# Job schedule of the HGRN2 level steps, and the fused output projection for the HGRN2 and attention rows

A Trainium2 kernel in Tile, reviewed for correctness before it was run.

## The reference

~~~python
import math
import jax, jax.numpy as jnp
from jax import lax
import numpy as np
D_MODEL = 1024
BATCH = 1
SEQ = 512
DEPTH = 2
D_FF = 4 * D_MODEL
EPS = 1e-6
NEG_BIG = -1e30
M_HEADS = 4
M_DIM = D_MODEL // 16
M_WIDTH = M_HEADS * M_DIM
M_CONV = 4
M_CHUNK = 128
A_HEADS = 4
A_DIM = D_MODEL // 16
A_WIDTH = A_HEADS * 2 * A_DIM
ROT_DIM = A_DIM // 4
ROPE_THETA = 500000.0
Q_BLOCK = 128
H_HEADS = 4
H_DK = D_MODEL // 16
H_DV = D_MODEL // 16
H_WIDTH = H_HEADS * H_DV
H_CHUNK = 64
D_MIX = M_WIDTH + A_WIDTH + H_WIDTH
M_COLS = 4 * M_WIDTH + 2 * M_HEADS
A_COLS = 3 * A_WIDTH
H_COLS = 4 * H_WIDTH
D_IN = M_COLS + A_COLS + H_COLS
kernel_name = 'hymba_style_mlstm_diffattn_hgrn2'
def rmsnorm(x, g):
    xf = x.astype(jnp.float32)
    y = xf * lax.rsqrt(jnp.mean(xf * xf, axis=-1, keepdims=True) + EPS)
    return (y * g.astype(jnp.float32)).astype(x.dtype)
def causal_dwconv(x, w):
    K = w.shape[0]
    T = x.shape[1]
    xp = jnp.pad(x, ((0, 0), (K - 1, 0), (0, 0)))
    out = xp[:, 0:T] * w[0]
    for j in range(1, K):
        out = out + xp[:, j:j + T] * w[j]
    return out
def partial_rope(x, pos):
    half = ROT_DIM // 2
    inv = ROPE_THETA ** (-jnp.arange(half, dtype=jnp.float32) / half)
    ang = pos.astype(jnp.float32)[:, None] * inv[None, :]
    cos = jnp.cos(ang)[:, None, :]
    sin = jnp.sin(ang)[:, None, :]
    x1 = x[..., :half]
    x2 = x[..., half:ROT_DIM]
    r1 = x1 * cos - x2 * sin
    r2 = x2 * cos + x1 * sin
    return jnp.concatenate([r1, r2, x[..., ROT_DIM:]], axis=-1)
def to_chunks(a, L):
    B, H, T = a.shape[:3]
    a = a.reshape((B, H, T // L, L) + a.shape[3:])
    return jnp.moveaxis(a, 2, 0)
def from_chunks(a):
    a = jnp.moveaxis(a, 0, 2)
    B, H, NC, L = a.shape[:4]
    return a.reshape((B, H, NC * L) + a.shape[4:])
def mlstm_chunkwise(q, k, v, i_pre, f_pre):
    B, H, T, d = q.shape
    L = M_CHUNK
    k = k * (d ** -0.5)
    logf = jax.nn.log_sigmoid(f_pre)
    xs = (to_chunks(q, L), to_chunks(k, L), to_chunks(v, L), to_chunks(i_pre, L), to_chunks(logf, L))
    causal = jnp.tril(jnp.ones((L, L), dtype=bool))
    def step(carry, xs_c):
        C, n, m = carry
        qb, kb, vb, ib, fb = xs_c
        b = jnp.cumsum(fb, axis=-1)
        D = b[..., :, None] - b[..., None, :] + ib[..., None, :]
        D = jnp.where(causal, D, NEG_BIG)
        inter = b + m[..., None]
        m_t = jnp.maximum(jnp.max(D, axis=-1), inter)
        S = jnp.einsum('bhtd,bhsd->bhts', qb, kb) * jnp.exp(D - m_t[..., None])
        scale = jnp.exp(inter - m_t)
        num = jnp.einsum('bhts,bhsv->bhtv', S, vb) + scale[..., None] * jnp.einsum('bhvk,bhtk->bhtv', C, qb)
        den = jnp.sum(S, axis=-1) + scale * jnp.einsum('bhk,bhtk->bht', n, qb)
        h = num / jnp.maximum(jnp.abs(den), jnp.exp(-m_t))[..., None]
        bL = b[..., -1]
        g = bL[..., None] - b + ib
        m_new = jnp.maximum(bL + m, jnp.max(g, axis=-1))
        w_s = jnp.exp(g - m_new[..., None])
        decay = jnp.exp(bL + m - m_new)
        C_new = decay[..., None, None] * C + jnp.einsum('bhs,bhsv,bhsk->bhvk', w_s, vb, kb)
        n_new = decay[..., None] * n + jnp.einsum('bhs,bhsk->bhk', w_s, kb)
        return (C_new, n_new, m_new), h
    init = (jnp.zeros((B, H, d, d), jnp.float32), jnp.zeros((B, H, d), jnp.float32), jnp.zeros((B, H), jnp.float32))
    _, h = lax.scan(step, init, xs)
    return from_chunks(h)
def mlstm_mixer(q_pre, k_pre, v, o_pre, i_pre, f_pre, conv_w, gate_b, norm_g):
    B, T, _ = q_pre.shape
    f32 = jnp.float32
    qk = jax.nn.silu(causal_dwconv(jnp.concatenate([q_pre, k_pre], axis=-1).astype(f32), conv_w.astype(f32)))
    q, k = qk[..., :M_WIDTH], qk[..., M_WIDTH:]
    heads = lambda a: a.reshape(B, T, M_HEADS, M_DIM).transpose(0, 2, 1, 3)
    gb = gate_b.astype(f32)
    i_g = (i_pre.astype(f32) + gb[0]).transpose(0, 2, 1)
    f_g = (f_pre.astype(f32) + gb[1]).transpose(0, 2, 1)
    h = mlstm_chunkwise(heads(q), heads(k), heads(v.astype(f32)), i_g, f_g)
    h = rmsnorm(h.transpose(0, 2, 1, 3), norm_g)
    h = jax.nn.sigmoid(o_pre.astype(f32)).reshape(B, T, M_HEADS, M_DIM) * h
    return h.reshape(B, T, M_WIDTH)
def diff_attention(q, k, v, qn_g, kn_g, lam_vec, subln_g, lambda_init):
    B, T, _ = q.shape
    f32 = jnp.float32
    pos = jnp.arange(T)
    q = rmsnorm(q.astype(f32).reshape(B, T, A_HEADS, 2, A_DIM), qn_g)
    k = rmsnorm(k.astype(f32).reshape(B, T, A_HEADS, 2, A_DIM), kn_g)
    q = partial_rope(q.reshape(B, T, A_HEADS * 2, A_DIM), pos).reshape(B, T, A_HEADS, 2, A_DIM)
    k = partial_rope(k.reshape(B, T, A_HEADS * 2, A_DIM), pos).reshape(B, T, A_HEADS, 2, A_DIM)
    q = q * (A_DIM ** -0.5)
    v = v.astype(f32).reshape(B, T, A_HEADS, 2 * A_DIM).transpose(0, 2, 1, 3)
    kt = k.transpose(0, 2, 3, 1, 4)
    lv = lam_vec.astype(f32)
    lam = jnp.exp(jnp.sum(lv[0] * lv[1])) - jnp.exp(jnp.sum(lv[2] * lv[3])) + lambda_init
    NB = T // Q_BLOCK
    qb = q.reshape(B, NB, Q_BLOCK, A_HEADS, 2, A_DIM).transpose(1, 0, 3, 4, 2, 5)
    kpos = jnp.arange(T)
    def block(args):
        qi, bi = args
        s = jnp.einsum('bhcqd,bhckd->bhcqk', qi, kt)
        qpos = bi * Q_BLOCK + jnp.arange(Q_BLOCK)
        mask = qpos[:, None] >= kpos[None, :]
        p = jax.nn.softmax(jnp.where(mask, s, NEG_BIG), axis=-1)
        a = p[:, :, 0] - lam * p[:, :, 1]
        return jnp.einsum('bhqk,bhkv->bhqv', a, v)
    o = lax.map(block, (qb, jnp.arange(NB)))
    o = o.transpose(1, 0, 3, 2, 4).reshape(B, T, A_HEADS, 2 * A_DIM)
    o = rmsnorm(o, subln_g) * (1.0 - lambda_init)
    return o.reshape(B, T, A_WIDTH)
def hgrn2_chunkwise(q, logf, k, v):
    B, H, T, dk = q.shape
    dv = v.shape[-1]
    L = H_CHUNK
    xs = (to_chunks(q, L), to_chunks(logf, L), to_chunks(k, L), to_chunks(v, L))
    causal = jnp.tril(jnp.ones((L, L), dtype=bool))[..., None]
    def step(S, xs_c):
        qb, gb, kb, vb = xs_c
        Bc = jnp.cumsum(gb, axis=-2)
        diff = Bc[..., :, None, :] - Bc[..., None, :, :]
        decay = jnp.exp(jnp.where(causal, diff, NEG_BIG))
        A = jnp.einsum('bhtk,bhsk,bhtsk->bhts', qb, kb, decay)
        o = jnp.einsum('bhts,bhsv->bhtv', A, vb) + jnp.einsum('bhtk,bhkv->bhtv', qb * jnp.exp(Bc), S)
        BL = Bc[..., -1:, :]
        S_new = jnp.exp(BL[..., 0, :])[..., None] * S + jnp.einsum('bhsk,bhsv->bhkv', kb * jnp.exp(BL - Bc), vb)
        return S_new, o
    _, o = lax.scan(step, jnp.zeros((B, H, dk, dv), jnp.float32), xs)
    return from_chunks(o)
def hgrn2_mixer(q_pre, f_pre, i_pre, g_pre, lb, norm_g):
    B, T, _ = q_pre.shape
    f32 = jnp.float32
    heads = lambda a, dd: a.astype(f32).reshape(B, T, H_HEADS, dd).transpose(0, 2, 1, 3)
    q = jax.nn.silu(heads(q_pre, H_DK))
    fp = heads(f_pre, H_DK)
    lbh = lb.reshape(H_HEADS, 1, H_DK)
    f = lbh + (1.0 - lbh) * jax.nn.sigmoid(fp)
    logf = jnp.log(f)
    k = (1.0 - lbh) * jax.nn.sigmoid(-fp)
    v = heads(i_pre, H_DV)
    o = hgrn2_chunkwise(q, logf, k, v).transpose(0, 2, 1, 3)
    o = rmsnorm(o, norm_g) * jax.nn.silu(g_pre.astype(f32)).reshape(B, T, H_HEADS, H_DV)
    return o.reshape(B, T, H_WIDTH)
def setup_inputs(seed: int = 0) -> dict:
    key = jax.random.key(seed)
    ks = jax.random.split(key, 20)
    f32 = jnp.float32
    nrm = lambda k, shp, s: jax.random.normal(k, shp, f32) * s
    f_bias = jnp.broadcast_to(jnp.linspace(3.0, 6.0, M_HEADS, dtype=f32), (DEPTH, M_HEADS))
    mlstm_gate_b = jnp.stack([nrm(ks[4], (DEPTH, M_HEADS), 0.1), f_bias + nrm(ks[5], (DEPTH, M_HEADS), 0.1)], axis=1)
    return {
        'x': jax.random.normal(ks[0], (BATCH, SEQ, D_MODEL), f32),
        'norm1_g': 1.0 + nrm(ks[1], (DEPTH, D_MODEL), 0.02),
        'w_in': nrm(ks[2], (DEPTH, D_MODEL, D_IN), D_MODEL ** -0.5),
        'mlstm_conv_w': nrm(ks[3], (DEPTH, M_CONV, 2 * M_WIDTH), M_CONV ** -0.5),
        'mlstm_gate_b': mlstm_gate_b,
        'mlstm_norm_g': 1.0 + nrm(ks[6], (DEPTH, M_DIM), 0.02),
        'diff_q_norm_g': 1.0 + nrm(ks[7], (DEPTH, A_DIM), 0.02),
        'diff_k_norm_g': 1.0 + nrm(ks[8], (DEPTH, A_DIM), 0.02),
        'diff_lambda': nrm(ks[9], (DEPTH, 4, A_DIM), 0.1),
        'diff_subln_g': 1.0 + nrm(ks[10], (DEPTH, 2 * A_DIM), 0.02),
        'hgrn_lb_param': nrm(ks[11], (DEPTH, H_HEADS * H_DK), 1.0),
        'hgrn_norm_g': 1.0 + nrm(ks[12], (DEPTH, H_DV), 0.02),
        'w_out': nrm(ks[13], (DEPTH, D_MIX, D_MODEL), D_MIX ** -0.5),
        'norm2_g': 1.0 + nrm(ks[14], (DEPTH, D_MODEL), 0.02),
        'w_up': nrm(ks[15], (DEPTH, D_MODEL, D_FF), D_MODEL ** -0.5),
        'w_down': nrm(ks[16], (DEPTH, D_FF, D_MODEL), D_FF ** -0.5),
    }
def reference(x, norm1_g, w_in, mlstm_conv_w, mlstm_gate_b, mlstm_norm_g, diff_q_norm_g, diff_k_norm_g,
              diff_lambda, diff_subln_g, hgrn_lb_param, hgrn_norm_g, w_out, norm2_g, w_up, w_down):
    sm = jax.nn.softmax(hgrn_lb_param.astype(jnp.float32), axis=0)
    lower_bounds = jnp.cumsum(sm, axis=0) - sm[0]
    split_at = np.cumsum([M_WIDTH, M_WIDTH, M_WIDTH, M_WIDTH, M_HEADS, M_HEADS,
                          A_WIDTH, A_WIDTH, A_WIDTH,
                          H_WIDTH, H_WIDTH, H_WIDTH])
    for l in range(DEPTH):
        lambda_init = 0.8 - 0.6 * math.exp(-0.3 * l)
        h = rmsnorm(x, norm1_g[l])
        u = jnp.einsum('btd,de->bte', h, w_in[l])
        (mq, mk, mv, mo, mi, mf, aq, ak, av, hq, hf, hi, hg) = jnp.split(u, split_at, axis=-1)
        y_m = mlstm_mixer(mq, mk, mv, mo, mi, mf, mlstm_conv_w[l], mlstm_gate_b[l], mlstm_norm_g[l])
        y_a = diff_attention(aq, ak, av, diff_q_norm_g[l], diff_k_norm_g[l], diff_lambda[l], diff_subln_g[l], lambda_init)
        y_h = hgrn2_mixer(hq, hf, hi, hg, lower_bounds[l], hgrn_norm_g[l])
        mix = jnp.concatenate([y_m, y_a, y_h], axis=-1).astype(x.dtype)
        x = x + jnp.einsum('bte,ed->btd', mix, w_out[l])
        h2 = rmsnorm(x, norm2_g[l])
        a = jnp.square(jax.nn.relu(jnp.einsum('btd,df->btf', h2, w_up[l])))
        x = x + jnp.einsum('btf,fd->btd', a, w_down[l])
    return x
_drawn_inputs = setup_inputs
def setup_inputs(seed=0):
    import zlib
    import numpy as np
    out = dict(_drawn_inputs(seed))
    spreads = {}
    factors = {'mlstm_norm_g': 8.0,
     'diff_q_norm_g': 4.968,
     'diff_k_norm_g': 4.705,
     'diff_subln_g': 4.471,
     'hgrn_lb_param': 3.101,
     'hgrn_norm_g': 8.0}
    for name, (base, spread) in spreads.items():
        noise = np.random.default_rng([zlib.crc32(name.encode()), seed]).standard_normal(out[name].shape)
        drawn = base * np.exp(spread * noise) if base else spread * noise
        out[name] = __import__('jax').numpy.asarray(drawn.astype(out[name].dtype))
    for name, factor in factors.items():
        out[name] = (out[name] * factor).astype(out[name].dtype)
    return out
~~~

## The kernel before

This version passed the check below.

Parts that the change does not touch are left out, as marked.

~~~python
import math
from contextlib import ExitStack
import concourse.bass as bass
import concourse.tile as tile
from concourse import mybir
from concourse._compat import with_exitstack
F32 = mybir.dt.float32
F32R = mybir.dt.float32r
U8 = mybir.dt.uint8
AF = mybir.ActivationFunctionType
ALU = mybir.AluOpType
AX = mybir.AxisListType
P = 128
D = 1024
T = 512
NT = T // P
KT = D // P
DEPTH = 2
DFF = 4 * D
EPS = 1e-6
NEG = -1e30
LEVELS = (1, 2, 4, 8, 16, 32, 64)
C_IDENT, C_TRI, C_UM, C_NM, C_BO, C_COS, C_SIN = 0, 128, 256, 384, 896, 898, 930
C_N = 962
S4 = 1024
WP = 1056
WARM = 2
TOP = 1 << 24
ORDER = ("duduuduuduu", "uuduudududu", "uuuduuduudd")
RB = 3
COLS = dict(mq=0, mk=256, mv=512, mo=768, aq=1032, ak=1544, av=2056, hq=2568, hf=2824, hi=3080)
def const_arrays():
# ... lines 33 to 35 left out
    c[:, C_IDENT:C_IDENT + P] = np.eye(P)
    c[:, C_TRI:C_TRI + P] = r[:, None] <= r[None, :]
    c[:, C_UM:C_UM + P] = np.where(r[:, None] <= r[None, :], 0.0, -NEG)
    c[:, C_NM + 384:C_NM + 512] = np.where(r[None, :] <= r[:, None], 0.0, NEG)
    c[:64, C_BO] = 1.0
    c[64:, C_BO + 1] = 1.0
    half = 8
    inv = (np.float32(500000.0) ** (-np.arange(half, dtype=np.float32) / np.float32(half))).astype(np.float32)
    ang = (np.arange(T, dtype=np.float32)[:, None] * inv[None, :]).astype(np.float32)
    for base, f in ((C_COS, np.cos), (C_SIN, np.sin)):
        tab = f(ang.astype(np.float64)).astype(np.float32).reshape(NT, P, half)
        c[:, base:base + NT * half] = tab.transpose(1, 0, 2).reshape(P, NT * half)
    m = np.zeros((P, len(LEVELS), 64), np.float32)
    for li, n in enumerate(LEVELS):
        blk = np.arange(64) // n
        m[:, li] = ((r[:, None] // n) == 2 * blk[None, :])
    return c, m
@with_exitstack
def hybrid_kernel(ctx, tc, x, norm1_g, w_in, conv_w, gate_b, mlstm_g, qn_g, kn_g, lam_v, subln_g,
                  lb_param, hgrn_g, w_out, norm2_g, w_up, w_down, cst, msk, out):
    nc = tc.nc
    nc.scalar.preload_act_table_set('natural_log_exp_and_others')
    pool = ctx.enter_context(tc.tile_pool(name="main", bufs=1))
    pp = ctx.enter_context(tc.tile_pool(name="ps", bufs=1, space=bass.MemoryType.PSUM))
    uid = [0]
    def sb(shape, tag, dt=F32, bufs=1):
        uid[0] += 1
        return pool.tile(shape, dt, name=f"{tag}_{uid[0]}", tag=tag, bufs=bufs)
    def ps(tag):
        uid[0] += 1
        return pp.tile([P, 512], F32, name=f"p{tag}_{uid[0]}", tag=tag, bufs={"mm": 4, "hx": 1, "ax": 2, "pv": 1}[tag])
    act = nc.scalar.activation
    V = nc.vector
    mm = nc.tensor.matmul
    xs = [pool.tile([P, D], F32, name=f"x{i}", tag=f"x{i}") for i in range(NT)]
    cs = pool.tile([P, C_N], F32, name="cst", tag="cst")
    big = pool.tile([P, 9 * S4], F32, name="big", tag="big")
    mid = []
    def view(v, shape):
        if len(shape) == 1:
            return v
        names = "abcd"[:len(shape)]
        kw = {k: d for k, d in zip(names[1:], shape[1:])}
        return v.rearrange(f"p ({' '.join(names)}) -> p {' '.join(names)}", **kw)
    def slab(a, n, shape=None, off=0):
        area, a = (mid[-1], a - 7) if 7 <= a < 13 else (big, a - 6 if a >= 13 else a)
        return view(area[:, a * S4 + off:a * S4 + off + n], shape or (n,))
    def middle(dt=F32):
# ... lines 84 to 97 left out
    mk = pool.tile([P, len(LEVELS), 64], U8, name="msk", tag="msk")
# ... lines 99 to 103 left out
    sel = pool.tile([P, 4], F32R, name="sel", tag="sel")
    def bc(ap, n):
        return ap.unsqueeze(len(ap.shape)).broadcast_to(list(ap.shape) + [n])
    def rep(ap, n):
        return ap.unsqueeze(1).broadcast_to([ap.shape[0], n] + list(ap.shape[1:]))
    def flat(t):
        names = "abcd"[:len(t.shape) - 1]
        return t if len(names) == 1 else t.rearrange(f"p {' '.join(names)} -> p ({' '.join(names)})")
    def rsqrt_mean(ss, n, width):
        v = sb([P, width], f"rv{width}", bufs=4 - width // 8)
# ... lines 114 to 127 left out
    def load_params(l):
        R = 25
# ... lines 130 to 143 left out
        def finish():
# ... lines 145 to 157 left out
            for w in range(2):
# ... lines 159 to 163 left out
                V.tensor_mul(tb[:, 3], sin, rep(g1, NT))
                tabs.append(tb)
            V.tensor_mul(lv[:, 0], lv[:, 0], lv[:, 1])
            V.tensor_mul(lv[:, 1], lv[:, 2], lv[:, 3])
# ... lines 168 to 204 left out
    def block_panel(raw, fresh, add):
# ... lines 206 to 211 left out
        with tc.high_priority():
            if fresh is not None:
                nc.sync.dma_start(out=v3(raw), in_=rows(fresh))
            for b in add:
                nc.gpsimd.dma_start(out=v3(raw), in_=rows(b), accum_op=ALU.add)
            halves(hi, lo, raw, S4)
        return v3(hi), v3(lo)
    def panel(src, n, gain, prio=None, queue=nc.sync):
        w = src.shape[0] // P * n
        raw = sb([P, WP], "wraw", bufs=2)
# ... lines 222 to 225 left out
        with tc.high_priority(prio):
            queue.dma_start(out=v3(raw), in_=src.rearrange("(k p) n -> p k n", p=P))
            if gain is None:
                halves(hi, lo, raw, w)
            else:
                l, c0 = gain
                for k in range(w // n):
                    ch = slice(k * n, (k + 1) * n)
                    g = gcols[l][:, c0 + k:c0 + k + 1]
                    act(hi[:, ch], raw[:, ch], AF.Copy, scale=g)
                    V.scalar_tensor_tensor(lo[:, ch], raw[:, ch], g, hi[:, ch].bitcast(F32),
                                           op0=ALU.mult, op1=ALU.subtract)
        return v3(hi), v3(lo)
    def nat_mm(pt, n, sh, sl, wh, wl, kts, first, last):
        nk = len(kts)
        for j, (a, b) in enumerate(kts):
            mm(pt[:, :n], sh(a), wh[:, b], start=first and j == 0, stop=False)
            mm(pt[:, :n], sh(a), wl[:, b], start=False, stop=False)
            mm(pt[:, :n], sl(a), wh[:, b], start=False, stop=last and j == nk - 1)
    def t_mm(pt, wh, wl, c, hh, hl, tok, first, last):
        col = slice(c * P, (c + 1) * P)
        for k in range(4):
            mm(pt, wh[:, k, col], hh[:, k, tok], start=first and k == 0, stop=False)
            mm(pt, wh[:, k, col], hl[:, k, tok], start=False, stop=False)
            mm(pt, wl[:, k, col], hh[:, k, tok], start=False, stop=last and k == 3)
    def by_tok(t, i):
        return lambda k: t[k // 4][:, k % 4, i * P:(i + 1) * P]
    def by_tile(t, i):
        return lambda k: t[:, i, k]
    def mean_sq(i, ss, scratch, a):
        c = slice(a * 512, a * 512 + 512)
        act(scratch, xs[i][:, c], AF.Square, accum_out=ss[:, a:a + 1])
        if a == 0:
            return None
        v = sb([P, 1], "nv", bufs=4)
        V.tensor_scalar(v, ss[:, 0:1], ss[:, 1:2], 1.0 / D, op0=ALU.add, op1=ALU.mult)
        V.tensor_scalar(v, v, EPS, 0.0, op0=ALU.add, op1=ALU.add)
        return v
    def rsqrt(y, v):
# ... lines 265 to 269 left out
        V.tensor_mul(y, y, t)
    def split_T(i, hh, hl, a, z=None):
        pt = ps("ax")
        for k in range(4):
# ... lines 274 to 277 left out
        V.tensor_sub(hl[a][:, :, i * P:(i + 1) * P], pv, dh.bitcast(F32))
        if z is not None:
            nc.scalar.copy(z[:, a * 4:(a + 1) * 4, i * P:(i + 1) * P], pv)
    def hgrn_levels(st):
        q, f, k = st["q"], st["f"], st["k"]
        DG = slab(0, 2 * S4, (2, 8, P))
# ... lines 284 to 292 left out
        def ends(m, w):
            return flat(E[m]).rearrange("p (b w) -> p b w", w=2)[:, :, w]
        def pads(n):
            for g in range(2):
                rw = slice(g * 64, g * 64 + 64)
                nc.scalar.copy(qts[n % 2][rw, g].rearrange("p (b m) -> p b m", m=LEVELS[n]), half(q, 1, LEVELS[n])[rw])
        def first():
            for b in range(2):
                nc.gpsimd.memset(qts[b][64:128, 0], 0.0)
                nc.gpsimd.memset(qts[b][0:64, 1], 0.0)
            qk = slab(7, S4, (2, T))
            V.tensor_mul(qk, q, k)
            V.tensor_mul(q, q, f)
            pads(0)
            dp = ps("hx")
            for p in range(2):
                for j in range(NT):
                    c = (p * 4 + j) * 2
                    mm(dp[:, c:c + 2], qk[:, p, j * P:(j + 1) * P], bones, start=True, stop=True)
            dd = sb([P, 2, 8], "mgt")
            V.tensor_copy(flat(dd), dp[:, 0:16])
            for p in range(2):
                V.tensor_mul(DG[:, p], rep(ident, 8), bc(dd[:, p], P))
            for m in LEVELS:
                V.tensor_mul(flat(E[2 * m]), ends(m, 0), ends(m, 1))
        def level(n):
            def go():
                m = LEVELS[n]
                for p in range(2):
                    pt = ps(("hx", "ax")[p])
                    for j in range(NT):
                        mm(pt[:, j * P:(j + 1) * P], k[:, p, j * P:(j + 1) * P],
                           qts[n % 2][:, :, p * 256 + j * 64:p * 256 + (j + 1) * 64], start=True, stop=True)
                    dst = DG[:, p].rearrange("p r (b w m) -> p r b w m", w=2, m=m)[:, :, :, 1]
                    V.copy_predicated(dst, rep(mk[:, n].rearrange("p (b m) -> p b m", m=m), 8),
                                      pt.rearrange("p (r b m) -> p r b m", r=8, m=m))
                for t, w in ((q, 1), (k, 0)):
                    V.tensor_mul(half(t, w, m), half(t, w, m), bc(ends(m, 1 - w), m))
                if n + 1 < len(LEVELS):
                    pads(n + 1)
            return go
        kT = [slab(2, 512, (4, P), off=512 * a) for a in range(2)]
        k0, q3 = (slab(3, 2 * P, (2, P), off=2 * P * a) for a in range(2))
        def far():
            for p in range(2):
                V.tensor_scalar(k0[:, p], k[:, p, 0:P], E[P][:, p, 1:2], 0.0, op0=ALU.mult, op1=ALU.add)
                V.tensor_scalar(q3[:, p], q[:, p, 3 * P:], E[P][:, p, 2:3], 0.0, op0=ALU.mult, op1=ALU.add)
            for a in range(2):
                pt = ps(("hx", "ax")[a])
                for p in range(2):
                    tiles = (k[:, p, 0:P], k[:, p, 2 * P:3 * P]) if a == 0 else (k0[:, p], k[:, p, P:2 * P])
                    for i, t in enumerate(tiles):
                        nc.tensor.transpose(pt[:, (2 * p + i) * P:(2 * p + i + 1) * P], t, ident)
                nc.scalar.copy(flat(kT[a]), pt)
        st["blocks"] = DG, kT, q3
        first()
        steps.extend([level(n) for n in range(len(LEVELS))] + [far])
    def hgrn_out(st, mixH):
        DG, (k128, k256), q3 = st["blocks"]
        q, v, sg = st["q"], st["hv"], st["sg"]
        states = slab(4, 768, (6, P))
        nc.gpsimd.memset(states, 0.0)
        for n, base in ((4, 0), (2, 4)):
            pt = ps("hx")
            for b in range(n):
                p = b // (n // 2)
                cv = slice(p * P, (p + 1) * P)
                dst = pt[:, b * P:(b + 1) * P]
                if n == 4:
                    mm(dst, k128[:, b], v[:, 2 * (b % 2), cv], start=True, stop=True)
                else:
                    for i in range(2):
                        mm(dst, k256[:, 2 * p + i], v[:, i, cv], start=i == 0, stop=i == 1)
            for g in range(2):
                rw = slice(g * 64, g * 64 + 64)
                src = pt[rw, 0:n * P].rearrange("p (b e) -> p b e", e=P)[:, :, rw]
                (nc.scalar.copy, V.tensor_copy)[g](states[rw, base:base + n, rw], src)
        ss = sb([P, NT, 4], "hss")
        sq = view(st["yd"][:, 0:S4], (NT, 256))
        for j in range(NT):
            po = ps("hx")
            for p in range(2):
                both = po[:, p * P:(p + 1) * P]
                parts = []
                if j % 2:
                    parts.append((q[:, p, j * P:(j + 1) * P], states[:, 2 * p + j // 2]))
                if j >= 2:
                    parts.append((q[:, p, 2 * P:3 * P] if j == 2 else q3[:, p], states[:, 4 + p]))
                for n, (a, b) in enumerate(parts):
                    mm(both, a, b, start=n == 0, stop=False)
                for h in (2 * p, 2 * p + 1):
                    mm(po[:, h * 64:(h + 1) * 64], DG[:, p, 2 * j + h % 2], v[:, j, h * 64:(h + 1) * 64],
                       start=not parts, stop=not parts or h % 2 == 1)
            act(sq[:, j], po[:, 0:256], AF.Square)
            nc.scalar.copy(mixH[:, j], po[:, 0:256])
            V.tensor_reduce(out=ss[:, j], in_=sq[:, j].rearrange("p (h d) -> p h d", d=64), axis=AX.X, op=ALU.add)
        y = rsqrt_mean(flat(ss), 64, 16)
        mv = flat(mixH).rearrange("p (g d) -> p g d", d=64)
        V.tensor_mul(mv, mv, bc(y, 64))
        V.tensor_mul(mixH, mixH, sg)
    def mlstm_gates(st):
        gt = st["gt"]
        ig = gt[:, :, 0:4]
        fg = gt[:, :, 4:8]
        t1 = sb([P, NT, 4], "mg1")
        t2 = sb([P, NT, 4], "mg2")
        lf = sb([P, NT, 4], "mlf")
        V.tensor_scalar(t1, fg, -1.0, 0.0, op0=ALU.mult, op1=ALU.add)
        V.tensor_max(t1, t1, fg)
        act(t1, t1, AF.Exp, scale=-1.0)
        act(lf, t1, AF.Ln, bias=1.0)
        V.tensor_scalar(t2, t1, 1.0, -1.0, op0=ALU.add, op1=ALU.add)
# ... lines 405 to 415 left out
        F = sb([P, NT, 4], "mF")
# ... lines 417 to 429 left out
        M = rows[cur]
# ... lines 431 to 449 left out
    def mlstm_conv(st, prm):
        raw, cv = st["raw"], st["cv"]
        w = prm["pc"]
        for c in range(4):
# ... lines 454 to 461 left out
            if c < 2:
                V.tensor_mul(cv[:, c], cv[:, c], raw[:, c])
            else:
                V.scalar_tensor_tensor(cv[:, c], cv[:, c], 0.125, raw[:, c], op0=ALU.mult, op1=ALU.mult)
        kz = st["kz"]
# ... lines 467 to 469 left out
    def mlstm(st, gs, mixM, done):
# ... lines 471 to 474 left out
        C = slab(7, 260, (2, 130))
        far = slab(7, 520, (2, 2, 2, 65), off=260)
        nc.gpsimd.memset(C, 0.0)
        pt = ps("ax")
# ... lines 479 to 493 left out
        for t in range(2):
            pt = ps("hx")
            for i in range(2):
                mm(pt[:, i * 130:(i + 1) * 130], cv[:, t, (2 + i) * P:(3 + i) * P], C[:, t], start=True, stop=True)
            V.tensor_mul(far[:, t], pt[:, 0:260].rearrange("p (i g e) -> p i g e", i=2, g=2),
                         bc(we[:, 1, :, 2 * t:2 * t + 2], 65))
        off = (0, 256, 384, 640)
        ss = sb([P, NT, 4], "mss")
        for h in range(4):
# ... lines 503 to 507 left out
            PT = slab(0, 768, off=768 * (h % 2))
# ... lines 509 to 520 left out
            for i in range(NT):
                j0 = i // 2 * 2
                for j in range(j0, i + 1):
                    mm(pv[:, i], PT[:, off[j] + (i - j) * P:off[j] + (i - j + 1) * P], vx[:, j, h],
                       start=j == j0, stop=j == i)
            V.tensor_add(pv[:, 2:4], pv[:, 2:4], far[:, t, :, g])
            den = sb([P, NT], "mden", bufs=2)
            mh = mixM[:, :, h * 64:(h + 1) * 64]
            sq = slab(2, 256, (NT, 64), off=512 + 256 * (h % 2))
            with tc.high_priority(TOP if h == 3 else None):
                V.tensor_copy(den, pv[:, :, 64])
                V.scalar_tensor_tensor(den, den, -1.0, den, op0=ALU.mult, op1=ALU.max)
# ... lines 533 to 564 left out
    def attention(st, prm):
# ... lines 566 to 593 left out
        def values(i, h):
# ... lines 595 to 610 left out
            if h < 3:
                return None
            on = slab(14, 512, (4, P), off=512)
            pv = po.rearrange("p (h d) -> p h d", h=4)
# ... lines 615 to 621 left out
            V.tensor_mul(on, on, bc(y, P))
            return lambda: mix_T(flat(on), 4, st["mA"][0][:, i], st["mA"][1][:, i], prm["pc"][:, 20:21], "ax")
        units = [(i, h) for i in range(NT) for h in range(4)]
        q_turn(0, 0)
        scores(*units[0])
        q_turn(0, 1)
        mixed = None
        for u, unit in enumerate(units):
            if u + 1 < len(units):
                scores(*units[u + 1])
                i, h = units[u + 1]
# ... lines 633 to 637 left out
            mixed = turn
        late.append(mixed)
    def mix_T(src, nb, dh, dl, gcol, tag="hx"):
        tp = ps(tag)
# ... lines 642 to 645 left out
        V.scalar_tensor_tensor(dl, tv, gcol, dh.bitcast(F32), op0=ALU.mult, op1=ALU.subtract)
    jobs = []
    prms = {}
    layers = []
    late = []
    steps = []
    def add_layer(l):
        S = {}
        layers.append(S)
        tags = [("h0", "h1", "h2", "h3"), ("ya", "yb", "yc", "yd")]
        HT, YT = tags[l % 2], tags[1 - l % 2]
        Y = dict(zip(("ya", "yb", "yc", "yd"), YT))
# ... lines 658 to 681 left out
        def start(l=l):
            if l == 0:
                for n, f in enumerate(S["norm1"]):
                    for i in range(NT):
                        for c in range(0, D, 512):
                            if n == 0:
                                f(i, slice(c, c + 512))
                            else:
                                late.append(lambda f=f, i=i, c=c: f(i, slice(c, c + 512)))
            if l == 0:
                prms[0] = prms[0]()
            S["prm"] = prms[l]
            late.append(rows_R)
            for y in ("ya", "yb", "yc", "yd"):
                S[y] = pair(Y[y])
            mid.append(middle())
            for n, y, a in (("q", "ya", 0), ("f", "ya", 1), ("k", "yb", 1)):
                S[n] = view(S[y][:, a * S4:(a + 1) * S4], (2, T))
# ... lines 700 to 712 left out
        def mix_operands(name, tags, nk):
            if len(tags) == 1:
                t = pair(tags[0], F32R)
                S[name] = [view(t[:, a * S4:(a + 1) * S4], (NT, nk, P)) for a in (0, 1)]
            else:
                S[name] = [view(pair(t, F32R), (NT, nk, P)) for t in tags]
        def nat_group(c0, n, evac, first=None, after=None):
            pts = {}
            npan = KT * n // 1024 if n == 512 else 2
            kk = KT // npan
            for a in range(npan):
                def go(w, a=a):
                    if a == 0 and first:
                        first()
                    for i in range(NT):
                        if a == 0:
                            pts[i] = ps("mm")
                        nat_mm(pts[i], n, by_tok(S["hh"], i), by_tok(S["hl"], i), *w,
                               [(a * kk + k, k) for k in range(kk)], a == 0, a == npan - 1)
                        if a == npan - 1:
                            evac(pts[i], i)
                    if a == npan - 1 and after:
                        after()
                jobs.append((w_in[l, a * kk * P:(a + 1) * kk * P, c0:c0 + n], n, (l, a * kk), go))
        def t_group(w, g0, c0, hs, evac, halves=1, after=None):
            pts = {}
            for a in range(2):
                def go(wt, a=a):
                    hh, hl = hs()
                    for th in range(halves):
# ... lines 743 to 750 left out
                    if a == 1 and after:
                        after()
                jobs.append((w[l, a * 512:(a + 1) * 512, c0:c0 + 256], 256, (l, g0 + 4 * a), go))
        def t_panel(c0, evac, after=None):
            t_group(w_in, 0, c0, lambda: (S["hh"], S["hl"]), evac, 1, after)
        def ev_hihg(pt, i):
            with tc.high_priority():
# ... lines 758 to 761 left out
        def ev_hq(pt, c, _):
            if l == 0 and c == 0:
                V.tensor_add(sel, ident[:, 0:4], ident[:, 32:36])
                mf = slab(13, len(LEVELS) * 64, (len(LEVELS), 64))
                nc.sync.dma_start(out=mf, in_=msk)
                V.tensor_copy(mk, mf)
# ... lines 768 to 788 left out
        def ev_mv(pt, i):
# ... lines 790 to 792 left out
            if i == NT - 1:
# ... lines 794 to 796 left out
                mlstm(S, S["gs"], S["mixM"],
                      lambda t: mix_T(S["mixM"][:, t], 2, S["mM"][0][:, t], S["mM"][1][:, t], pc[:, 16:17], ("hx", "ax")[t % 2]))
        def mix_H():
            mix_operands("mH", (YT[0],), 2)
            for t in range(NT):
                mix_T(S["mixH"][:, t], 2, S["mH"][0][:, t], S["mH"][1][:, t], S["prm"]["pc"][:, 17:18])
        def ev_mqk(base):
            def f(pt, c, _):
# ... lines 805 to 807 left out
        def ev_ak(pt, i):
            raw = sb([P, 8, 64], "r2", bufs=RB)
            qk_tile(pt, i, S["r"][:, i:i + 1], S["prm"]["tabs"][1], raw)
            late.append(lambda: k_turn(raw, S["kT"][:, :, i * P:(i + 1) * P], S["prm"]["pc"][:, 19:20]))
        def ev_aq(pt, i):
            qk_tile(pt, i, S["r"][:, i:i + 1], S["prm"]["tabs"][0], S["q_nat"][:, i])
            if i == NT - 1:
                mix_operands("mA", (YT[1], "mA"), 4)
                attention(S, S["prm"])
        def ev_av(pt, i):
            with tc.high_priority():
                act(S["av"][:, i], pt, AF.Copy, scale=S["r"][:, i:i + 1])
        nat_group(COLS["ak"], 512, ev_ak, start)
        t_panel(COLS["hq"], ev_hq)
        t_panel(COLS["hf"], ev_hf, lambda: hgrn_levels(S))
        nat_group(COLS["av"], 512, ev_av)
        nat_group(COLS["aq"], 512, ev_aq)
        nat_group(COLS["mo"], 264, ev_mo, first_mo)
        nat_group(COLS["hi"], 512, ev_hihg, None, lambda: hgrn_out(S, S["mixH"]))
        t_panel(COLS["mq"], ev_mqk(0), mix_H)
        t_panel(COLS["mk"], ev_mqk(2), lambda: mlstm_conv(S, S["prm"]))
        nat_group(COLS["mv"], 256, ev_mv)
        def nat_rows(w, r0, st, done):
            held = []
            def go(wt):
                held.append(wt)
                if len(held) < 2:
                    return
                for i in range(NT):
                    hi, lo = st(i)
                    for hf in range(2):
                        cols = slice(hf * 512, hf * 512 + 512)
                        pt = ps("mm")
                        nat_mm(pt, 512, hi, lo, *held[hf], [(0, 0), (1, 1)], True, True)
                        with tc.high_priority():
                            V.tensor_add(xs[i][:, cols], xs[i][:, cols], pt)
                        done(i, cols)
            for c0 in (0, 512):
                jobs.append((w[l, r0:r0 + 256, c0:c0 + 512], 512, None, go))
        def nat_pair(w, r0, nk, st, n, add, done):
            kk = 1024 // n
            for c0 in range(0, D, n):
                pts = {}
                for a in range(0, nk, kk):
                    def go(wt, a=a, c0=c0, pts=pts):
                        for i in range(NT):
                            hi, lo = st(i)
                            for hf in range(n // 512):
                                cw = slice(hf * 512, hf * 512 + 512)
                                if a == 0:
                                    pts[i, hf] = ps("mm")
                                nat_mm(pts[i, hf], 512, hi, lo, wt[0][:, :, cw], wt[1][:, :, cw],
                                       [(a + k, k) for k in range(kk)], a == 0, a + kk == nk)
                                if a + kk == nk:
                                    cols = slice(c0 + hf * 512, c0 + hf * 512 + 512)
                                    with tc.high_priority():
                                        add(i, cols, pts[i, hf])
                                    done(i, cols)
                    jobs.append((w[l, r0 + a * P:r0 + (a + kk) * P, c0:c0 + n], n, None, go))
        def add_rows(i, cols, pt):
            V.tensor_add(xs[i][:, cols], xs[i][:, cols], pt)
        def add_scaled(i, cols, pt):
            V.scalar_tensor_tensor(xs[i][:, cols], pt, S["r2"][:, i:i + 1], xs[i][:, cols], op0=ALU.mult, op1=ALU.add)
        def norm2(i, cols):
            if i == 0 and cols.start == 0:
                ys = [view(pair(y, F32R), (4, T)) for y in YT]
                S["h2"] = ys[0:2], ys[2:4]
                S["z"] = slab(2, 4 * S4, (KT, T))
                S["ss"] = sb([P, NT, 2], "nss", bufs=2)
                S["r2"] = sb([P, NT], "nr", bufs=2)
                S["r"] = sb([P, NT], "nnr", bufs=2)
            a = cols.start // 512
            with tc.high_priority():
                split_T(i, *S["h2"], a, S["z"])
            v = mean_sq(i, S["ss"][:, i], slab(13, 512, off=512 * a), a)
            if a == 1:
                V.reciprocal(S["r2"][:, i:i + 1], v)
                rsqrt(S["r"][:, i:i + 1], v)
                if i == NT - 1:
                    steps.extend(blocks())
        def blocks():
            z = S["z"]
            b11, b12 = z[:, 0:4, 0:256], z[:, 0:4, 256:]
            b21, b22 = z[:, 4:8, 0:256], z[:, 4:8, 256:]
            x = slab(6, S4, (4, 256))
            F = S["F"] = {}
            def put(name, src, place):
                if place == 4:
                    S["mid"] = middle(F32R)
                t = pair(YT[place], F32R) if place < 4 else S["mid"][:, (place - 4) * 2 * S4:(place - 3) * 2 * S4]
                hi, lo = (view(t[:, a * S4:(a + 1) * S4], (4, 256)) for a in (0, 1))
                for k in (0, 2):
                    nc.scalar.copy(hi[:, k:k + 2], src[:, k:k + 2])
                    V.tensor_sub(lo[:, k:k + 2], src[:, k:k + 2], hi[:, k:k + 2].bitcast(F32))
                F[name] = hi, lo
            def scale(k0):
                if k0 == 0:
                    rows_R()
                for k in range(k0, k0 + 4):
                    V.scalar_tensor_tensor(z[:, k], z[:, k], gcols[l][:, KT + k:KT + k + 1], S["R"],
                                           op0=ALU.mult, op1=ALU.mult)
            def s2():
                put("b11", b11, 4)
                V.tensor_sub(x, b11, b12)
            def s3():
                put("t1", x, 5)
                V.tensor_sub(b12, b12, b22)
            def s5():
                put("t3", b12, 1)
            def s6():
                V.tensor_add(x, x, b22)
                put("t2", x, 6)
            def s8():
                V.tensor_sub(x, b21, x)
                put("t4", x, 2)
            return [lambda: scale(0), lambda: scale(4), s2, s3, lambda: put("b21", b21, 0), s5, s6, s8,
                    lambda: put("b22", b22, 3)]
        def none(i, cols):
            pass
        def st_of(name):
            return lambda i: (by_tile(S[name][0], i), by_tile(S[name][1], i))
        nat_pair(w_out, 768, 2, st_of("mH"), 512, add_rows, none)
        nat_pair(w_out, 256, 4, st_of("mA"), 512, add_rows, none)
        nat_rows(w_out, 0, st_of("mM"), norm2)
        NG = DFF // 512
        def relu2(src, r, q, ah, al):
            act(r, src, AF.Relu)
            act(q, r, AF.Square)
            nc.scalar.copy(ah, q)
            V.tensor_sub(al, q, ah.bitcast(F32))
        def up_first():
            def ev(base):
                def f(pt, c, tok):
                    if base + c == 0 and tok.start == 0:
                        S["ah"] = [sb([P, 4, T], y, F32R) for y in HT[0:2]]
                        S["al"] = [sb([P, 4, T], y, F32R) for y in HT[2:4]]
                    relu2(pt, slab(0, T, off=T * c)[:, tok], slab(1, T, off=T * c)[:, tok],
                          S["ah"][0][:, base + c, tok], S["al"][0][:, base + c, tok])
                return f
            for a in range(2):
                t_group(w_up, KT, a * 256, lambda: S["h2"], ev(2 * a), 2)
        def up_group(g):
            c0 = g * 512
            w = {(i, j): w_up[l, (j - 1) * 512:j * 512, c0 + (i - 1) * 256:c0 + i * 256]
                 for i in (1, 2) for j in (1, 2)}
            st = {}
            tmp = [slab(13 + n // 2, 512, off=512 * (n % 2)) for n in range(4)]
            def raw(tag):
                if "raw_" + tag not in S:
                    S["raw_" + tag] = pair(tag)
                return S["raw_" + tag][:, g % 2 * S4:(g % 2 + 1) * S4]
            def in_ring():
                return sb([P, WP], "wraw", bufs=2)
            def product(wt, name, tag):
                pt = ps(tag)
                wh, wl = wt
                hh, hl = S["F"][name]
                for c in range(2):
                    col = slice(c * P, (c + 1) * P)
                    dst = pt[:, c * 256:(c + 1) * 256]
                    for k in range(4):
                        mm(dst, wh[:, k, col], hh[:, k], start=k == 0, stop=False)
                        mm(dst, wh[:, k, col], hl[:, k], start=False, stop=False)
                        mm(dst, wl[:, k, col], hh[:, k], start=False, stop=k == 3)
                return pt
            def put(src, i, j):
                n = 2 * i + j
                tok = slice(j * 256, (j + 1) * 256)
                def two(v):
                    return v.rearrange("p (c t) -> p c t", c=2)
                relu2(two(src), two(slab(0, 512, off=512 * (n % 2))), two(slab(1, 512, off=512 * (n % 2))),
                      S["ah"][g % 2][:, 2 * i:2 * i + 2, tok], S["al"][g % 2][:, 2 * i:2 * i + 2, tok])
            def p1(wt):
                nc.scalar.copy(tmp[0], product(wt, "b11", "hx"))
            def p5(wt):
                st["5"] = product(wt, "t1", "ax")
            def p2(wt):
                V.tensor_add(tmp[3], product(wt, "b21", "pv"), tmp[0])
# ... lines 986 to 1000 left out
            def p3(wt):
                V.tensor_add(tmp[3], product(wt, "b22", "ax"), tmp[3])
                put(tmp[3], 0, 1)
            return [((lambda: block_panel(raw("mA"), w[1, 1], [])), p1),
                    ((lambda: block_panel(raw("kT"), w[2, 1], [w[2, 2]])), p5),
                    ((lambda: block_panel(in_ring(), w[1, 2], [])), p2),
                    ((lambda: block_panel(raw("mA"), None, [w[2, 1]])), p7),
                    ((lambda: block_panel(raw("kT"), None, [w[1, 1]])), p6),
                    ((lambda: block_panel(in_ring(), w[2, 2], [])), p4),
                    ((lambda: block_panel(raw("kT"), None, [w[1, 2]])), p3)]
        def down_group(g):
            def st(i):
                return tuple((lambda k, t=t[g % 2]: t[:, k, i * P:(i + 1) * P]) for t in (S["ah"], S["al"]))
            def done(i, cols):
                if g < NG - 1:
                    return
                if l + 1 < DEPTH:
                    for f in layers[l + 1]["norm1"]:
                        f(i, cols)
                else:
                    nc.sync.dma_start(out=out[0, i * P:(i + 1) * P, cols], in_=xs[i][:, cols])
            nat_pair(w_down, g * 512, 4, st, 512, add_rows if g else add_scaled, done)
        up_first()
        for g in range(NG):
            n = len(jobs)
            down_group(g)
            if g + 1 < NG:
                down = jobs[n:]
                del jobs[n:]
                up = [(prep, None, None, go) for prep, go in up_group(g + 1)]
                for s in ORDER[min(g, 1) if g + 2 < NG else 2]:
                    jobs.append((up if s == "u" else down).pop(0))
    for l in range(DEPTH):
        add_layer(l)
    AHEAD = 2
    pend = []
    load_gains(0)
    for n in range(AHEAD):
        pend.append(panel(*jobs[n][:3], 0, (nc.scalar, nc.sync)[n]))
        load_x(n + 1)
    load_x(3)
    prms[0] = load_params(0)
    nc.sync.dma_start(out=cs[:, P:], in_=cst[:, P:])
    for n, job in enumerate(jobs):
        if n + AHEAD < len(jobs):
            src, w, gain, _ = jobs[n + AHEAD]
            pend.append(src() if callable(src) else panel(src, w, gain))
        due = len(late)
        job[3](pend.pop(0))
        for f in late[:due]:
            f()
        del late[:due]
        if steps:
            steps.pop(0)()
_INS = ['x', 'norm1_g', 'w_in', 'mlstm_conv_w', 'mlstm_gate_b', 'mlstm_norm_g', 'diff_q_norm_g', 'diff_k_norm_g',
        'diff_lambda', 'diff_subln_g', 'hgrn_lb_param', 'hgrn_norm_g', 'w_out', 'norm2_g', 'w_up', 'w_down']
_OUTS = [((1, 512, 1024), 'float32')]
def kernel(**inputs):
# ... lines 1059 to 1067 left out
    for name, val in full.items():
        a = _np.ascontiguousarray(val)
        arrays[f"in_{name}_dram"] = a
        args.append(nc.dram_tensor(f"in_{name}_dram", a.shape, _mybir.dt.from_np(a.dtype), kind="ExternalInput").ap())
    for i, (shape, dtype) in enumerate(_OUTS):
        dt = _mybir.dt.from_np(_np.dtype(dtype))
        args.append(nc.dram_tensor(f"out_{i}_dram", shape, dt, kind="ExternalOutput").ap())
    with _tile.TileContext(nc) as tc:
        hybrid_kernel(tc, *args)
    r = _run(nc, [arrays], core_ids=[0])
    got = tuple(r.results[0][f"out_{i}_dram"] for i in range(len(_OUTS)))
    return got[0]
~~~

## The change

The change spreads the HGRN2 setup work more evenly. `first()` no longer runs inside the last `hf` job but becomes the first entry of `steps`, so one step follows each projection job. It also merges the two `w_out` passes for the HGRN2 rows and the attention rows into one PSUM accumulation over six K tiles. The residual `xs` is then added once per column block instead of twice, which saves VectorE work on PSUM.

~~~diff
--- before.py
+++ after.py
@@ -344,10 +344,9 @@
                     for i, t in enumerate(tiles):
                         nc.tensor.transpose(pt[:, (2 * p + i) * P:(2 * p + i + 1) * P], t, ident)
                 nc.scalar.copy(flat(kT[a]), pt)
         st["blocks"] = DG, kT, q3
-        first()
-        steps.extend([level(n) for n in range(len(LEVELS))] + [far])
+        steps.extend([first] + [level(n) for n in range(len(LEVELS))] + [far])
     def hgrn_out(st, mixH):
         DG, (k128, k256), q3 = st["blocks"]
         q, v, sg = st["q"], st["hv"], st["sg"]
         states = slab(4, 768, (6, P))
@@ -862,9 +861,10 @@
                                     cols = slice(c0 + hf * 512, c0 + hf * 512 + 512)
                                     with tc.high_priority():
                                         add(i, cols, pts[i, hf])
                                     done(i, cols)
-                    jobs.append((w[l, r0 + a * P:r0 + (a + kk) * P, c0:c0 + n], n, None, go))
+                    r = r0[a // kk] if isinstance(r0, tuple) else r0 + a * P
+                    jobs.append((w[l, r:r + kk * P, c0:c0 + n], n, None, go))
         def add_rows(i, cols, pt):
             V.tensor_add(xs[i][:, cols], xs[i][:, cols], pt)
         def add_scaled(i, cols, pt):
             V.scalar_tensor_tensor(xs[i][:, cols], pt, S["r2"][:, i:i + 1], xs[i][:, cols], op0=ALU.mult, op1=ALU.add)
@@ -925,10 +925,12 @@
         def none(i, cols):
             pass
         def st_of(name):
             return lambda i: (by_tile(S[name][0], i), by_tile(S[name][1], i))
-        nat_pair(w_out, 768, 2, st_of("mH"), 512, add_rows, none)
-        nat_pair(w_out, 256, 4, st_of("mA"), 512, add_rows, none)
+        def st_HA(i):
+            H, A = st_of("mH")(i), st_of("mA")(i)
+            return tuple((lambda k, h=h, a=a: h(k) if k < 2 else a(k - 2)) for h, a in zip(H, A))
+        nat_pair(w_out, (768, 256, 512), 6, st_HA, 512, add_rows, none)
         nat_rows(w_out, 0, st_of("mM"), norm2)
         NG = DFF // 512
         def relu2(src, r, q, ah, al):
             act(r, src, AF.Relu)
~~~

## The check

The check is the build for the chip, then a run in the instruction-level simulator with its race detector on. The run must end, and the outputs must be finite and agree with the reference within bounds. The ways it can end:

A. it passes
B. a data race: two accesses to the same memory (SBUF, PSUM or DRAM) that nothing orders, a PSUM bank conflict among them
C. a semaphore race: a wait that different increments can meet, or an increment or clear that is not ordered with a wait and can change what the wait sees
D. deadlock or hang: instructions wait on each other for ever, whether the build finds the cycle, the simulator stops, or the run times out
E. NaN or inf turns up in an output or on the way
F. wrong values: finite, but they differ from the reference by more than the check allows
G. a read of memory that was never written or still holds another tile's data, or an access out of bounds
H. the build refuses the kernel: no space, an operand or instruction that the hardware rules do not allow, or a check of the builder such as low-precision accumulation
I. the chip stops the program with an error

## The review, before the run

**The step shift, least trusted.** The main loop runs `job[3](...)`, then the due `late` entries, then one `steps.pop(0)()`. `hgrn_levels` is called in the second `hf` job. After it come four `av` jobs and four `aq` jobs, because `npan = KT * n // 1024` is 8·512/1024 = 4.

- Before: level 0 ran after hf1, levels 1–4 after av0–av3, levels 5 and 6 after aq0 and aq1, and `far` after aq2.
- After: `first` runs after hf1, levels 0–3 after av0–av3, levels 4–6 after aq0–aq2, and `far` after aq3.

Job aq3 is where `ev_aq` with `i == NT - 1` calls `mix_operands("mA", (YT[1], "mA"), 4)` and traces all of `attention`. So `far` is now traced after attention.

**What that crossing touches.** `k` is the second half of `S["yb"]`, from `("k", "yb", 1)`, and `S["yb"] = pair(Y["yb"])` has tag `YT[1]`. `mix_operands` calls `pair(YT[1], F32R)`, a second tile in that tag. The body of `pair` is not shown. `raw()` caches its result by hand, so `pair` evidently makes a new tile per call, and these tags appear single-buffered (`sb` defaults to `bufs=1`).

The new tile gets its slot at its first write, which is the `dh` write of the first `mix_T` in attention. That write needs the old `yb` released, and the release needs every reader of `k`. Those readers now include the transposes in `far`.

**Can the scheduler hoist `far` ahead?** It could move ready work, but `far` needs PSUM slots.

- For `a == 1` it takes `ps("ax")` and transposes `k[:, p, P:2 * P]` into it.
- Attention's `mix_T(..., "ax")` for token tiles 0, 1 and 2 is traced earlier. Only tile 3 goes to `late`.
- Tag `ax` has two slots, and tiles of one tag are first written in code order.
- The `ax` tiles of token tiles 0 and 1 can fill both slots. Neither is freed until its `dh` is written into the new `YT[1]` tile. Token tile 2's `ax` tile waits behind them, and `far`'s waits behind that.

The cycle is: `dh` write → slot of `YT[1]` → release of old `yb` → `far`'s transpose of `k` → `ax` slot → release of an earlier `mix_T` tile → `dh` write. No link can be reordered away. Before the change, `far` was traced one job ahead of the new allocation, so the last reader of `k` came first. Layer 0 already has this cycle, and slot allocation at build should report it.

**Other crossings of the shift.**
- `av` evacuates only in av3; levels 4–6 followed it before and still do, and level 3, which now follows it too, does not use `av`. Safe.
- `first` moves only past the `late` entries due at hf1. None from the shown code fall there.
- Nine steps finish at aq3, before `hgrn_out` in the last `hi` job. The count is enough for that consumer.
- Steps left by `blocks()` of layer 0 drain during the up/down jobs, so layer 1's queue starts empty.
- Attention scratch over `E` would also matter, since `far` still reads `E[P]`. The left-out lines hide this; it is secondary to the slot cycle.

**Fused output projection.**
- `kk = 2` and `nk = 6` give a = 0, 2, 4 and rows `r0[0..2]` = 768, 256, 512, each 256 high. They match mH tiles 0–1 and mA tiles 0–3.
- `st_HA` binds `h` and `a` as lambda defaults and uses `a(k - 2)`. Indices are correct.
- `start` is set only at `a == 0`, `stop` only at `a + kk == nk`. Each group owns one `mm` bank, so no other group's start flag clears its written bits, as the Trainium skill's "PSUM — Partial Sum Buffer" requires.
- Four `mm` tiles are held over three jobs with four buffers, and no other `mm` user runs between. Safe.
- The job count stays six, and the int path for `w_down` is unchanged.
- Numerics change only in fp32 summation order.

Chances: A 5%, B 1%, C 1%, D 82%, E 1%, F 4%, G 4%, H 1%, I 1%.

Forecast: D.

## The result

The version deadlocked.

~~~text
DeadlockException: Deadlock detected!
Tile mpf_1134_8041 (needed by I-8042, InstMemset from kernel.py::409) is waiting for a slot of tag 'mpf' of pool 'main' (bufs=1); all of that tag's slots are held by mpf_309_1831.
Tile r2_682_4896 (needed by I-4897, InstDMACopy from kernel.py::143) is waiting for a slot of tag 'r2' of pool 'main' (bufs=3); all of that tag's slots are held by r2_314_1867, r2_676_4876, r2_679_4883.
Tile yb_183_1212 (needed by I-1361, InstActivation from kernel.py::644) is waiting for a slot of tag 'yb' of pool 'main' (bufs=1); all of that tag's slots are held by yb_43_231.
Tile pax_251_1474 (needed by I-1475, InstMatmult from kernel.py::588) is waiting for a slot of tag 'ax' of pool 'ps' (bufs=2); all of that tag's slots are held by pax_223_1356, pax_250_1467.
Tile phx_292_1667 (needed by I-1668, InstMatmult from kernel.py::345) is waiting for a slot of tag 'hx' of pool 'ps' (bufs=1); all of that tag's slots are held by phx_257_1502.
Tile pmm_368_2331 (needed by I-2332, InstMatmult from kernel.py::242) is waiting for a slot of tag 'mm' of pool 'ps' (bufs=4); all of that tag's slots are held by pmm_347_2126, pmm_348_2139, pmm_360_2223, pmm_361_2236.
Tile whi_373_2384 (needed by I-2387, InstTensorCopy from kernel.py::203) is waiting for a slot of tag 'whi' of pool 'main' (bufs=3); all of that tag's slots are held by whi_358_2212, whi_363_2250, whi_366_2324.
Tile wraw_423_2691 (needed by I-2694, InstDMACopy from kernel.py::227) is waiting for a slot of tag 'wraw' of pool 'main' (bufs=2); all of that tag's slots are held by wraw_372_2383, wraw_416_2655.
If the tiles on a line above must be live at the same time, raise bufs= for their tag or give some of them another tag.
  line 1077, in kernel: with _tile.TileContext(nc) as tc:
~~~

## The repair

A later version passed the same check. Against the failing version:

~~~diff
--- before.py
+++ after.py
@@ -339,19 +339,20 @@
                 V.tensor_scalar(q3[:, p], q[:, p, 3 * P:], E[P][:, p, 2:3], 0.0, op0=ALU.mult, op1=ALU.add)
             for a in range(2):
                 pt = ps(("hx", "ax")[a])
                 for p in range(2):
                     tiles = (k[:, p, 0:P], k[:, p, 2 * P:3 * P]) if a == 0 else (k0[:, p], k[:, p, P:2 * P])
                     for i, t in enumerate(tiles):
                         nc.tensor.transpose(pt[:, (2 * p + i) * P:(2 * p + i + 1) * P], t, ident)
                 nc.scalar.copy(flat(kT[a]), pt)
         st["blocks"] = DG, kT, q3
-        steps.extend([first] + [level(n) for n in range(len(LEVELS))] + [far])
+        first()
+        steps.extend([level(n) for n in range(len(LEVELS))] + [far])
     def hgrn_out(st, mixH):
         DG, (k128, k256), q3 = st["blocks"]
         q, v, sg = st["q"], st["hv"], st["sg"]
         states = slab(4, 768, (6, P))
         nc.gpsimd.memset(states, 0.0)
         for n, base in ((4, 0), (2, 4)):
             pt = ps("hx")
             for b in range(n):
                 p = b // (n // 2)
~~~

## Why

**The reordering.** `steps.extend([first] + [level(n) for n in range(len(LEVELS))] + [far])` adds one entry to the list. The main loop pops one entry per job, so every level and `far` now come one job later. `hgrn_levels` is called in the last `hf` job. Nine pops follow: hf1 takes `first`, av0–av3 take levels 0–3, aq0–aq2 take levels 4–6, and aq3 takes `far`. In the earlier version `far` came after aq2. In aq3, `ev_aq` with `i == NT - 1` runs `mix_operands("mA", (YT[1], "mA"), 4)` and traces the attention units, so `far` is now traced after them.

**Code order in the message.** Tag `yb` is `YT[1]` only in layer 0. The holder `yb_43_231` is the older tile, and the code makes it the home of `k` through `("k", "yb", 1)`. The tile `yb_183_1212` comes next. Its first writer is I-1361, an activation at line 644 inside `mix_T`, on a tile that matches `pax_223_1356`. Later come `pax_250_1467`, `pax_251_1474` and `phx_257_1502`. Last comes `phx_292_1667`, whose first write I-1668 is at line 345, the transpose in `far` (the `a == 0` turn, which takes `hx`).

**Who waits for whom.**
- I-1361 waits for the `yb` slot. `yb_43` is released only after every reader of `k`, and `far` is the last of them.
- `far`'s transpose I-1668 waits for the single `hx` slot, held by `phx_257`, which is traced earlier, inside the attention work.
- Attention itself is stuck: `pax_251`, at line 588, waits for an `ax` slot. One slot is held by `pax_223`, whose reader is I-1361. The other is held by `pax_250`.

Six instruction numbers lie between 1467 and 1474. That fits four transposes, the `dh` write and the `dl` write of a second `mix_T`, which would also write `yb_183`. This is a count, not something the tool states.

So an early write waits for a late reader, and the late reader waits for a bank held by the early work. The lines for `mpf`, `r2`, `mm`, `whi` and `wraw` name waiting tiles traced after `far`. They fit work piled up behind the stall.

**The repair.** It restores `first()` as a direct call and removes it from `steps`. `far` is again traced after aq2, before `mix_operands` asks for the new `yb` tile and before attention's `hx` and `ax` tiles. Its reads of `k` and its two PSUM tiles then come first in code order, so the cycle is cured, not silenced. No buffer count changed.

The fused projection (`st_HA`, the tuple `r0`) is untouched by the repair and passed with it, so it does not cause the fault by itself, and the cycle above lies in work traced before it.

**Not settled.** What keeps `phx_257` from being released is in lines left out. That it depends on the attention work blocked at I-1475 or I-1361 is likely but not shown. The cycle closes without it: `far`'s `a == 1` transpose also reads `k`, and its `ax` tile, later in code order, cannot get a slot before `pax_251` does. `pax_223` waits for I-1361, and by the count above `pax_250` waits for the same `yb` tile.

## On a chip

The build stopped, so no program reached a chip, and the slots exist only while the schedule is made. If such an order were turned into waits, the engines would wait for ever: the Trainium skill's "Debugging Trainium Hangs" lists an unsatisfiable set of dependencies or semaphore waits as a cause of hangs. Nothing shown ran it.

## The review in hindsight

The review was right. The deciding step was counting the pops against the jobs, which put `far` after aq3, and then seeing that aq3's `mix_operands` takes a second tile of tag `YT[1]` while `k` still lives in the first.

The review closed the cycle at `far`'s `a == 1` tile, through `ax`. That cycle holds, as far as the instruction numbers show: the tile stands behind `pax_251`, and both `ax` slots are held by `mix_T` tiles that wait for the new `yb` tile. The review passed over an earlier block. The loop `pt = ps(("hx", "ax")[a])` asks for `hx` first, and the printed table gives `"hx": 1`. The tool has `far` stuck there, at `phx_292`, before it reaches `ax`. Which tile holds `hx` depends on lines left out, so only the order of the two tags could have been read.

The claim that the `mix_T` tiles of token tiles 0 and 1 fill both `ax` slots fits the instruction numbers. The next `ax` waiter, however, is at line 588, outside `mix_T`, and not the `mix_T` of token tile 2.

"No link can be reordered away" rested on the hidden body of `pair`, which had to make a new tile in a single-buffered tag. The tool's `yb` line confirms that.

## What to carry to other kernels

When work is dealt out one step per job, adding one step at the front delays every later step by a job. Recount which job each step lands after, and look for a job that takes a new tile in a single-buffered tag. The last reader of the old tile must be traced before the work that needs the new one if that reader also needs a scarce PSUM slot which the new work can hold. Check every slot each step asks for, not only one of them.
